# A change to a kernel

A Trainium2 kernel in raw Bass. Each change is traced through the code before it is run; then its result is given, and at the end why.

## The inputs

From the reference program:

~~~python
D_MODEL = 1024
BATCH = 1
SEQ = 256
DEPTH = 2
CHUNK = 64
RMS_EPS = 1e-6
DN_HEADS = 4
DN_DK = 128
DN_DV = 128
DN_CONV = 4
DN_QKV = 2 * DN_HEADS * DN_DK + DN_HEADS * DN_DV
DN_VAL = DN_HEADS * DN_DV
RET_HEADS = 4
RET_DK = 128
RET_DV = 128
RET_QK = RET_HEADS * RET_DK
RET_VAL = RET_HEADS * RET_DV
ROPE_BASE = 10000.0
GN_EPS = 1e-5
POOL_WINDOWS = (2, 4, 8, 16)
POOL_GROUPS = 4
POOL_GROUP = 128
POOL_WIDTH = POOL_GROUPS * POOL_GROUP
N_BRANCH = 3
D_FF = -(-8 * D_MODEL // (3 * 256)) * 256
IN_SIZES = (DN_QKV, DN_VAL, DN_HEADS, DN_HEADS, RET_QK, RET_QK, RET_VAL, RET_VAL, POOL_WIDTH, N_BRANCH * D_MODEL)
D_IN = sum(IN_SIZES)
HEAD_DIM = 64
ROPE_THETA = 10000.0
NORM_EPS = 1e-6
BLOCK = 128
A_HEADS = 6
IDX_HEADS = 8
IDX_DIM = 64
TOPK_MAX = 256
B_GROUPS = ((128, 1), (512, 4), (2048, 16))
B_HEADS_PER_GROUP = 4
B_HEADS = B_HEADS_PER_GROUP * len(B_GROUPS)
C_HEADS = 8
C_KV_HEADS = 2
C_WINDOW = 128
N_BRANCHES = 3
D_FF_2 = 4 * D_MODEL
def setup_inputs(seed=0):
    out = dict(first_inputs(seed))
    for name, value in second_inputs(seed + 1).items():
        if name != "x":
            out[name + "_2"] = value
    return out
def setup_inputs(seed=0):
    import zlib
    import numpy as np
    out = dict(_drawn_inputs(seed))
    spreads = {}
    factors = {'attn_norm_2': 3.274, 'idx_k_norm_2': 5.746, 'sinks_2': 8.0}
    for name, (base, spread) in spreads.items():
        noise = np.random.default_rng([zlib.crc32(name.encode()), seed]).standard_normal(out[name].shape)
        drawn = base * np.exp(spread * noise) if base else spread * noise
        out[name] = __import__('jax').numpy.asarray(drawn.astype(out[name].dtype))
    for name, factor in factors.items():
        out[name] = (out[name] * factor).astype(out[name].dtype)
    return out
~~~

## The kernel

This version passes the check below. Parts that the changes do not touch are left out, as marked.

~~~python
from contextlib import ExitStack
from itertools import chain
import numpy as np
import concourse.bass as bass
from concourse import mybir
F32 = mybir.dt.float32
F32R = mybir.dt.float32r
I32 = mybir.dt.int32
OP = mybir.AluOpType
AF = mybir.ActivationFunctionType
AX = mybir.AxisListType.X
P = 128
T = 256
D = 1024
DEPTH = 2
# ... lines 16 to 20 left out
RING = 4
TAIL = 2
# ... lines 23 to 26 left out
    at = 0
# ... lines 28 to 48 left out
class Job:
    def __init__(self, name, layer, ntile, nk, first, lead=False, tokens=False):
        self.name, self.layer, self.ntile, self.nk = name, layer, ntile, nk
        self.first, self.lead, self.tokens = first, lead, tokens
        self.nchunk = 4 if tokens else ntile * nk // 8
        self.banks = {}
    def steps(self):
        over = 0
        for c in range(self.nchunk):
            if self.lead and c == 0:
                continue
            full = self.ntile if c == self.nchunk - 1 else 8 * (c + 1) // self.nk // 2 * 2
            if self.tokens:
                over, done = 0, [0, 1] if c == self.nchunk - 1 else []
            else:
                done = list(range(over, full, 2))
                over = max(over, full + full % 2)
            yield ([self.first] if self.lead and c == 1 else []) + [self.first + c], done
def plan():
    jobs, at = {}, [0]
    def add(name, layer, ntile, nk, ring=None, lead=False, tokens=False, chunks=None):
        j = jobs[name, layer] = Job(name, layer, ntile, nk, at[0], lead, tokens)
        j.nchunk = chunks or j.nchunk
        at[0] += j.nchunk
        for m0 in range(0, ntile, 1 if tokens else 2):
            j.banks[m0] = next(ring) if ring else m0 // 2
# ... lines 75 to 77 left out
    four = turn(4, 5, 6, 7)
    for L in (0, 1):
# ... lines 80 to 85 left out
        jobs["mix", L] = [next(four), next(four)]
        add("gate0", L, 8, 8, four)
        add("gate1", L, 8, 8, four)
        add("wdn", L, 8, 4, four)
# ... lines 90 to 96 stand in the diff
        five = turn(6, 7, 0, 1, 2)
        add("q2a", L, 11, 8, five, lead=True)
        add("v2a", L, 2, 8, five, tokens=True)
        add("v2b", L, 2, 8, five, tokens=True)
# ... lines 101 to 104 left out
        add("wa", L, 8, 3, two)
        add("gate2", L, 8, 8, two)
# ... lines 107 to 113 stand in the diff
JOBS, NCHUNK = plan()
SHARED = {146 * L + c for L in (0, 1) for c in (4, 8, 12, 51, 54, 57, 60, 63)}
# ... lines 116 to 119 left out
    def up(self, *name, also=None):
        self.n += 1
        for key in (name, also):
            if key:
                assert self.value.setdefault(key, self.n) == self.n, key
        return self.sem, 1
    def now(self):
        assert self.n > 0
        return self.sem, self.n
    def at(self, *name):
        return self.sem, self.value[name] if self.counted else 1
# ... lines 131 to 138 left out
def wide(ap, axis, n):
    shape = list(ap.shape)
    shape.insert(axis, n)
    return ap.unsqueeze(axis).broadcast_to(shape)
def v3(t, n=T):
    return t[:, :].rearrange("p (m t) -> p m t", t=n)
def pair(t, j):
    return t[:, 512 * j:512 * j + 512]
def block(t, b):
    return t[:, 128 * b:128 * b + 128]
def rest(steps):
    for _ in steps:
        pass
# ... lines 152 to 161 left out
def after_step(steps, n, prepare):
    for i, s in enumerate(steps):
        yield s
        if i == n:
            prepare()
# ... lines 167 to 187 stand in the diff
ROPES += [(m, 2, "q2b") for m in range(11, 27, 2)]
def program(nc, ins, out):
    with ExitStack() as ctx:
# ... lines 191 to 201 left out
        hi, lo_v, lo_g, proj = signal("whi"), signal("wlo_dve"), signal("wlo_pool"), signal("proj")
        a_evac, v_evac = signal("evac_act"), signal("evac_dve")
        a_norm, v_norm, g_norm, e_norm = (signal(n) for n in ("norm_act", "norm_dve", "norm_pool", "norm_pe"))
# ... lines 205 to 209 left out
        a_br, v_br, g_br = (signal(n) for n in ("branch_act", "branch_dve", "branch_pool"))
        a_ffn, v_ffn = signal("ffn_act"), signal("ffn_dve")
        at = [16640]
        def sb(name, shape, dt=F32, offset=None):
            n = 4
            for x in shape[1:]:
                n *= x
            if offset is None:
                offset = at[0]
# ... lines 219 to 234 stand in the diff
        assert nslots >= 30, nslots
        area = nc.alloc_sbuf_tensor_at("area", [P, 30 * 1024], F32, offset=region)
        def slot(i, n=1):
            return area[:, 1024 * i:1024 * (i + n)]
        def slot_r(name, i, k):
            return sb(name, [P, k, T], F32R, offset=region + 4096 * i)
        bank = [ctx.enter_context(nc.psum_tensor(f"bank{i}", [P, 512], F32)) for i in range(8)]
        def C(name, table=CONST1):
            o, w = table[name]
            return cst[:, o:o + w]
        def C2(name):
            return C(name, CONST2)
        def Q(name, layer):
            first = layer < DEPTH
# ... lines 249 to 251 left out
        def xp(j):
            return xT[:, 2 * j:2 * j + 2, :].rearrange("p k t -> p (k t)")
        GAIN = {"mixpre0": Q("mixpre", 0), "mixpre1": Q("mixpre", 1), "ffnpre0": Q("ffnpre", 0), "ffnpre1": Q("ffnpre", 1),
# ... lines 255 to 278 left out
        R0, R1 = slot(0, 2), slot(2, 2)
        KZ, ST, RR, OR, SR, O2 = slot(4), slot(5), slot(6, 2), slot(8), slot(9), slot(10)
        PA, PB, PC = slot(25), slot(26), slot(22)
# ... lines 282 to 288 stand in the diff
        AB2, tmp2 = (SM[:, c:c + 16].rearrange("p (s c) -> p s c", s=2) for c in (192, 224))
        AB = SM[:, 192:208].rearrange("p (s c) -> p c s", s=2)
        sm3 = small[:, 0:64].rearrange("p (k c) -> p k c", c=8)
        QF = slot(0, 7)
# ... lines 293 to 320 left out
        def wlo_at(i):
            return (lo_g if i in SHARED else lo_v).at(i)
# ... lines 323 to 428 left out
        def scalar(a):
            table = [None]
            def ln_exp():
# ... lines 432 to 434 left out
            def act(dst, src, fn, scale=1.0, **more):
                if fn in (AF.Exp, AF.Ln):
                    ln_exp()
                elif fn in (AF.Silu, AF.Sigmoid, AF.Sin):
                    table[0] = str(fn)
                return a.activation(dst, src, fn, scale=scale, **more)
            def split(i):
                a.wait_ge(*landed(i))
                if i >= RING:
                    a.wait_ge(*proj.at("used", i - RING))
                a.copy(whi[:, i % RING, :], raw[:, i % RAW, :]).then_inc(*hi.up(i))
# ... lines 446 to 459 left out
            def high(norm, j, *ready):
                a.wait_ge(*ready)
                for k in (2 * j, 2 * j + 1):
                    h = act(hh[:, k, :], xT[:, k, :], AF.Copy, scale=GAIN[norm][:, k:k + 1])
                h.then_inc(*a_norm.up("high", norm, j))
            def square(norm, j):
                act(pair(SQ2, j), xp(j), AF.Square).then_inc(*a_norm.up("square", norm, j))
            def factor(norm, dst=RSB[:, :]):
                b = bank[NORM_BANK[norm]]
                a.wait_ge(*e_norm.at("sum", norm))
# ... lines 470 to 485 stand in the diff
                    square(then, j)
            def delta(L):
                act(hs(be), AB[:, 0:4, :], AF.Exp, scale=-1.0).then_inc(*a_dn.up("eb", L))
                a.wait_ge(*v_dn.at("u", L))
                act(u1, u1, AF.Exp, scale=-1.0).then_inc(*a_dn.up())
                a.wait_ge(*a_dn.now())
                act(u1, u1, AF.Ln, bias=C("one")).then_inc(*a_dn.up("soft", L))
                act(u2, Q("alog", L), AF.Exp).then_inc(*a_dn.up("rate", L))
                yield
                for j in range(4):
                    a.wait_ge(*e_dn.at("sums", L, j))
                    act(pair(SQ, j), bank[j][:, :], AF.Ln, bias=C("eps6")).then_inc(*a_dn.up("log", L, j))
# ... lines 498 to 614 left out
                merge(name, L, 3)
# ... lines 616 to 630 stand in the diff
                U3, A3 = v3(U), v3(QKV)
                def silu(m0):
# ... lines 633 to 635 left out
                    if m0 < 8:
                        a.wait_ge(*a_dn.now())
                        act(SQ[:, c], QKV[:, c], AF.Square).then_inc(*a_dn.up("sq", L, m0))
                def conv(m0):
                    a.wait_ge(*v_evac.at("qkv", L, m0))
                    for m in (m0, m0 + 1):
                        act(A3[:, m, :], U3[:, m, :], AF.Copy, scale=cw[:, m, 3:4]).then_inc(*a_dn.up("tap", L, m))
# ... lines 643 to 648 left out
                def rqk(m0):
                    a.copy(RQK[:, m0 * T:(m0 + 2) * T], copy_of("rqk", L, m0)[:, :]).then_inc(*a_evac.up("rqk", L, m0))
                def rv(m0):
# ... lines 652 to 670 left out
                a.wait_ge(*proj.at("wdn", L, 6))
                branch_high("wret", L, *v_ret.at("out", L))
# ... lines 673 to 680 stand in the diff
                def ffn(m0):
# ... lines 682 to 685 left out
                    a.wait_ge(*v_evac.at("gu", L, m0))
# ... lines 687 to 690 left out
                else:
                    for _ in range(8):
# ... lines 693 to 703 stand in the diff
                    yield 1
# ... lines 705 to 708 left out
            def second(L):
                norm = f"attn{L}"
                def keys():
                    a.wait_ge(*e_rope.at("half", L))
                    dst = REL[:, 256:512]
                    act(dst, bank[3][:, 0:T], AF.Ln, scale=1.0 / 64, bias=C("eps6")).then_inc(*a_rope.up("keylog", L))
                    a.wait_ge(*a_rope.now())
                    act(dst, dst, AF.Exp, scale=-0.5).then_inc(*a_rope.up("keyunit", L))
                def q_evac(name, base):
                    def evac(m0):
                        n = min(2, JOBS[name, L].ntile - m0)
                        m = m0 + base
                        if m == 10:
                            keys()
                        a.copy(QF[:, m * T:(m + n) * T], copy_of(name, L, m0)[:, 0:n * T]).then_inc(*a_evac.up(name, L, m0))
                        if m == 8:
                            a.wait_ge(*v_rope.at("key", L))
                            act(REL[:, 0:T], QF[:, 8 * T:9 * T], AF.Square).then_inc(*a_rope.up("keysquare", L))
# ... lines 727 to 737 left out
                def index(half):
# ... lines 739 to 743 left out
                    for c in range(2):
                        for k in range(4 // per):
                            a.wait_ge(*e_att.at("index", L, half, c, k))
                            act(rel[:, c, k * per:k * per + per, :], bank[2 * c + k][:, 0:per * nk].rearrange("p (n t) -> p n t", t=nk), AF.Relu,
                                scale=0.125 * 8.0 ** -0.5).then_inc(*a_att.up("rel", L, half, c, k))
# ... lines 749 to 782 left out
                def wb_high():
                    a.wait_ge(*proj.at("wa", L, 6))
# ... lines 785 to 789 left out
                def stream(then):
                    def evac(m0):
                        j = m0 // 2
# ... lines 793 to 807 stand in the diff
                    a.copy(FH[:, m0:m0 + 2, :], v3(f)).then_inc(*a_ffn.up("high", L, m0))
                def mlp(m0):
# ... lines 810 to 812 left out
                    a.wait_ge(*v_evac.at("up", L, m0))
                    act(f, f, AF.Square).then_inc(*a_ffn.up("square", L, m0))
                rest(project("up", L, mlp, lambda: factor(f"mlp{L}")))
# ... lines 816 to 822 stand in the diff
            a.wait_ge(s_par, 16)
# ... lines 824 to 835 left out
        def vector(v):
            def tt(dst, x, y, op):
                return v.tensor_tensor(dst, x, y, op)
            def ts(dst, x, s1, s2, op0, op1=None):
                return v.tensor_scalar(dst, x, s1, s2, op0, op1) if op1 else v.tensor_scalar(dst, x, s1, None, op0)
            def stt(dst, x, s, y, op0, op1):
                return v.scalar_tensor_tensor(out=dst, in0=x, scalar=s, in1=y, op0=op0, op1=op1)
            def split(i):
                if i not in SHARED:
                    v.wait_ge(*hi.at(i))
                    tt(wlo[:, i % RING, :], raw[:, i % RAW, :], whi[:, i % RING, :].bitcast(F32), OP.subtract).then_inc(*lo_v.up(i))
            def project(name, L, evac=None, hook=None):
                for chunks, done in JOBS[name, L].steps():
                    for i in chunks:
                        for s in STAGED[i]:
                            split(s)
                    if hook and len(chunks) == 2:
                        hook()
                    for m0 in done:
                        if evac:
                            evac(m0)
                    yield
            def bank_of(name, L, m0):
                return bank[JOBS[name, L].banks[m0]]
            def scaled(name, L, dst):
                def evac(m0):
                    v.wait_ge(*proj.at(name, L, m0))
                    tt(v3(dst[:, m0 * T:(m0 + 2) * T]), v3(bank_of(name, L, m0)), wide(RSB[:, :], 1, 2), OP.mult).then_inc(*v_evac.up(name, L, m0))
                return evac
            def low(norm, j):
                v.wait_ge(*a_norm.at("high", norm, j))
                for k in (2 * j, 2 * j + 1):
                    x = stt(hl[:, k, :], xT[:, k, :], GAIN[norm][:, k:k + 1], hh[:, k, :].bitcast(F32), OP.mult, OP.subtract)
                x.then_inc(*v_norm.up("low", norm, j))
            def factor(norm):
                v.wait_ge(*a_norm.at("factor", norm))
                if norm in BY_TOKEN:
                    w = v3(SQ2[:, 0:T], 128)
# ... lines 874 to 899 stand in the diff
                ts(be, be, 1.0, None, OP.add).then_inc(*v_dn.up())
# ... lines 901 to 904 left out
                ts(u1, a_, -1.0, None, OP.mult).then_inc(*v_dn.up())
# ... lines 906 to 908 left out
                stt(a_, a_, 0.0, u1, OP.max, OP.add).then_inc(*v_dn.up())
# ... lines 910 to 988 left out
                            v.tensor_copy(St, bank[1][:, :]).then_inc(*v_dn.up("S", L, n))
# ... lines 990 to 1052 left out
            def branch(name, L, merged=False):
                gate = BRANCH[name][3]
                def evac(m0):
# ... lines 1056 to 1059 left out
                    if name in FIRST_BRANCH:
                        tt(YY[:, c], b[:, :], gate[:, c], OP.mult).then_inc(*v_evac.up(name, L, m0))
                        return
                    tt(gate[:, c], b[:, :], gate[:, c], OP.mult).then_inc(*v_evac.up(name, L, m0))
                    if m0 == 6:
                        v.wait_ge(*v_evac.now())
                        v.wait_ge(*gated(BRANCH_BEFORE[name], L, m0))
                        tt(YY[:, c], YY[:, c], gate[:, c], OP.add).then_inc(*v_br.up("sum", name, L, m0))
                    if merged and m0:
                        merge(L, m0 // 2 - 1)
                yield from project(name, L, evac)
                if merged:
                    merge(L, 3)
# ... lines 1073 to 1088 stand in the diff
                U3, A3 = v3(U), v3(QKV)
                def conv(m0):
                    scaled("qkv", L, U)(m0)
# ... lines 1092 to 1134 left out
                run(mixers(dn, pooling(L)), fill)
                run(retention(L), fill)
# ... lines 1137 to 1144 stand in the diff
                    v.wait_ge(*a_ffn.at("high", L, i))
                    tt(FL[:, i, :], f_(i)[:, 0:T], FH[:, i, :].bitcast(F32), OP.subtract).then_inc(*v_ffn.up("low", L, i))
                def product(i):
                    v.wait_ge(*a_ffn.at("silu", L, i))
                    tt(f_(i)[:, 0:T], f_(i)[:, 0:T], f_(i)[:, T:2 * T], OP.mult).then_inc(*v_ffn.up("product", L, i))
                def ffn(m0):
                    i = m0 // 2
                    v.wait_ge(*proj.at("gu", L, m0))
                    tt(v3(f_(i)), v3(bank_of("gu", L, m0)), wide(RSB[:, :], 1, 2), OP.mult).then_inc(*v_evac.up("gu", L, m0))
# ... lines 1154 to 1157 left out
                gu = project("gu", L, ffn, lambda: factor(f"ffnpre{L}"))
                if L == 1:
                    for _ in range(8):
# ... lines 1161 to 1168 stand in the diff
                v.wait_ge(s_pos, 16)
                v.tensor_copy(ang, POS[:, 0:T]).then_inc(*v_rope.up())
                v.wait_ge(*v_rope.now())
                v.wait_ge(s_c2, 16)
                ts(ang, ang, C2("inv"), None, OP.mult).then_inc(*v_rope.up())
# ... lines 1174 to 1176 left out
                for name, dst, turn in (("sin", SIN, 0.0), ("cos", COS, 0.25)):
                    ts(n, ang, 1.0 / two_pi, turn, OP.mult, OP.add).then_inc(*v_rope.up())
                    v.wait_ge(*v_rope.now())
                    ts(n, n, big, None, OP.add).then_inc(*v_rope.up())
# ... lines 1181 to 1195 left out
            def second(L):
# ... lines 1197 to 1216 left out
                def q2a(m0):
# ... lines 1218 to 1228 left out
                def q2b(m0):
# ... lines 1230 to 1312 left out
                def gate2(m0):
                    if m0 == 0:
                        v.wait_ge(*v_evac.at("wa", L, 6))
# ... lines 1316 to 1324 left out
                rest(branch("wc", L, merged=True))
                def stream(name, then):
# ... lines 1327 to 1333 stand in the diff
                            low(then, j - 1)
# ... lines 1335 to 1341 stand in the diff
                    v.wait_ge(*a_ffn.at("high", L, m0))
                    tt(FL[:, m0:m0 + 2, :], v3(f_(m0)), FH[:, m0:m0 + 2, :].bitcast(F32), OP.subtract).then_inc(*v_ffn.up("low", L, m0))
                def mlp(m0):
                    v.wait_ge(*proj.at("up", L, m0))
                    stt(v3(f_(m0)), v3(bank_of("up", L, m0)), 0.0, wide(RSB[:, :], 1, 2), OP.max, OP.mult).then_inc(*v_evac.up("up", L, m0))
# ... lines 1347 to 1353 stand in the diff
                        x = stt(xT[:, k, :], xT[:, k, :], Q("final", L)[:, k:k + 1], RS[:, 0:T], OP.mult, OP.mult)
                    x.then_inc(*v_norm.up("out"))
# ... lines 1356 to 1366 left out
        def gpsimd(g):
            def tt(dst, x, y, op):
                return g.tensor_tensor(dst, x, y, op)
            def split(i):
                if i in SHARED:
                    g.wait_ge(*hi.at(i))
                    tt(wlo[:, i % RING, :], raw[:, i % RAW, :], whi[:, i % RING, :].bitcast(F32), OP.subtract).then_inc(*lo_g.up(i))
            def project(name, L, evac=None):
                for chunks, done in JOBS[name, L].steps():
                    for i in chunks:
                        for s in STAGED[i]:
                            split(s)
                    for m0 in done:
                        if evac:
                            evac(m0)
                    yield
            def squares(norm, j):
# ... lines 1384 to 1393 stand in the diff
                tt(v3(LT, 128), v3(MT, 128), wide(lev(s, True), 1, 8), OP.mult).then_inc(*g_dn.up("L", L, s))
            def delta(L):
# ... lines 1396 to 1465 left out
            def branch(name, L):
                gate = BRANCH[name][3]
                def evac(m0):
                    if name not in FIRST_BRANCH and m0 < 6:
                        c = slice(m0 * T, (m0 + 2) * T)
                        g.wait_ge(*v_evac.at(name, L, m0))
# ... lines 1472 to 1479 stand in the diff
            def first(L):
                qkv = project("qkv", L)
# ... lines 1482 to 1488 left out
                fill = chain(*(project(n, L) for n in ("pu", "z", "rqk", "rv", "rg", "gate0", "gate1")), branch("wdn", L),
                             project("gate2", L), branch("wpool", L))
                run(mixers(dn, pooling(L)), fill)
# ... lines 1492 to 1502 stand in the diff
                    f = QF[:, m * T:(m + n) * T]
                    if r == 0:
                        g.wait_ge(*v_rope.at("tables", L))
                    g.wait_ge(*e_rope.at("turned", L, r))
                    tt(v3(f), v3(f), wide(COS if kind == "key" else COSN, 1, n), OP.mult).then_inc(*g_rope.up("cos", L, r))
                def q2a(m0):
# ... lines 1509 to 1513 left out
                def q2b(m0):
# ... lines 1515 to 1529 left out
                fill = chain(project("q2b", L, q2b), flushing(), project("gate0", L), project("gate1", L), branch("wa", L),
                             project("gate2", L), branch("wb", L))
# ... lines 1532 to 1545 stand in the diff
            first(0)
            first(1)
# ... lines 1548 to 1550 left out
        def tensor(e):
            emptied = [None] * 8
            def fresh(b, then):
                if emptied[b]:
                    e.wait_ge(*emptied[b])
                emptied[b] = then
            def mm(ps, x, y, start, stop, skip=False):
                return e.matmul(ps, x, y, start=start, stop=stop, skip_group_check=skip)
            def mm3(ps, i, at, xh, xl, start, stop, skip=False):
                wh, wl = whi[:, i % RING, at:at + 128], wlo[:, i % RING, at:at + 128]
                mm(ps, wh, xh, start, False, skip)
                mm(ps, wh, xl, False, False, skip)
                return mm(ps, wl, xh, False, stop, skip)
# ... lines 1564 to 1572 stand in the diff
                job = JOBS[name, L]
                for chunks, done in job.steps():
                    if len(chunks) == 2:
                        b = job.banks[0]
                        e.wait_ge(*wlo_at(job.first))
                        e.wait_ge(*wlo_at(job.first + 1))
                        fresh(b, leaves(name, L, 0))
                        for j in range(4):
                            e.wait_ge(*ready(j))
# ... lines 1582 to 1609 left out
            def by_token(name, L):
                job = JOBS[name, L]
                for c in range(4):
# ... lines 1613 to 1617 left out
                    for j in range(2):
                        k = 2 * c + j
                        wh, wl = whi[:, i % RING, 512 * j:512 * j + 512], wlo[:, i % RING, 512 * j:512 * j + 512]
                        for s in range(2):
                            ps = bank[job.banks[s]][:, :]
                            xh, xl = hh[:, k, 128 * s:128 * s + 128], hl[:, k, 128 * s:128 * s + 128]
                            mm(ps, xh, wh, k == 0, False)
                            mm(ps, xl, wh, False, False)
                            x = mm(ps, xh, wl, False, k == 7)
                            if j == 1 and c == 3:
                                x.then_inc(*proj.up(name, L, s, also=("used", i) if s else None))
# ... lines 1629 to 1639 stand in the diff
                for k in range(nk - TAIL):
                    e.wait_ge(*ready(k))
                    e.wait_ge(*wlo_at(job.first + k))
                    for m in range(8):
                        x = term(k, m)
                    x.then_inc(*proj.up("used", job.first + k))
                for k in range(nk - TAIL, nk):
                    e.wait_ge(*ready(k))
                    e.wait_ge(*wlo_at(job.first + k))
                for j in range(4):
                    for k in range(nk - TAIL, nk):
                        for m in (2 * j, 2 * j + 1):
# ... lines 1652 to 1658 stand in the diff
                b = NORM_BANK[norm]
                fresh(b, a_norm.at("log", norm))
                for j in (1, 3):
                    e.wait_ge(*g_norm.at("squares", norm, j))
                    for k in range(2):
                        x = mm(bank[b][:, 0:T], C("ones"), pair(SQ2, j)[:, k * T:(k + 1) * T], (j, k) == (1, 0), (j, k) == (3, 1))
                x.then_inc(*e_norm.up("sum", norm))
            def post_sum(norm, j):
                b = NORM_BANK[norm]
                if j == 0:
                    fresh(b, a_norm.at("log", norm))
                e.wait_ge(*a_norm.at("square", norm, j))
                for k in range(2):
                    x = mm(bank[b][:, 0:T], C("ones"), pair(SQ2, j)[:, k * T:(k + 1) * T], (j, k) == (0, 0), (j, k) == (3, 1))
                if j == 3:
                    x.then_inc(*e_norm.up("sum", norm))
            def post(norm):
                return lambda m0: m0 and post_sum(norm, m0 // 2 - 1)
# ... lines 1677 to 1851 left out
            def first(L):
# ... lines 1853 to 1872 left out
                fill = chain(project("pu", L, *h), project("z", L, *h), project("rqk", L, *h), by_token("rv", L), project("rg", L, *h),
                             project("gate0", L, *h), project("gate1", L, *h), branch("wdn", L), project("gate2", L, *h), branch("wpool", L))
                run(mixers(dn, pooling(L)), fill)
# ... lines 1876 to 1889 stand in the diff
                def rope(r):
# ... lines 1891 to 1893 left out
                    else:
                        e.wait_ge(*a_evac.at(kind, L, (m - (11 if kind == "q2b" else 0)) // 2 * 2))
                    fresh(rope_bank(r), v_rope.at("sin", L, r))
                    mm(bank[rope_bank(r)][:, 0:n * T], C2("rot2"), QF[:, m * T:(m + n) * T], True, True).then_inc(*e_rope.up("turned", L, r))
                def q2a(m0):
# ... lines 1899 to 1906 left out
                def q2b(m0):
# ... lines 1908 to 1972 left out
                fill = chain(project("q2b", L, *h, after=q2b), flushing(), project("gate0", L, *h), project("gate1", L, *h), branch("wa", L),
                             project("gate2", L, *h), branch("wb", L))
# ... lines 1975 to 1984 stand in the diff
            first(0)
            first(1)
# ... lines 1987 to 1990 left out
        for engine in engines:
# ... lines 1992 to 2041 left out
    rest = 2.0 * np.pi - 6.28125
# ... lines 2043 to 2081 left out
def pack(order, inputs):
# ... lines 2083 to 2087 left out
    def tiles(a):
        k, m = a.shape[0] // P, a.shape[1] // P
        t = a.reshape(k, P, m, P).transpose(2, 0, 1, 3).reshape(-1, 8, P, P)
        return t.transpose(0, 2, 1, 3).reshape(-1, P, 1024)
    def rows(a):
# ... lines 2093 to 2095 left out
    def make(name, l):
# ... lines 2097 to 2106 left out
        direct = dict(wdn="w_branch_dn", wpool="w_branch_pool", wret="w_branch_ret", wout="w_out", wa="w_a_2", wb="w_b_2", wc="w_c_2",
                      wo="w_o_2", up="w_up_2")
        if name == "down":
            return rows(w["ffn_down"][l] if l < 2 else w["w_down_2"][l - 2])
# ... lines 2111 to 2117 stand in the diff
            return tiles(np.concatenate([c("aq"), c("ak"), c("ak"), c("iq"), c("ik"), c("ik"),
                                         c("ck", 0, 64), c("ck", 0, 64), c("ck", 64, 64), c("ck", 64, 64)], 1))
        if name == "q2b":
# ... lines 2121 to 2188 left out
~~~

## The check

Each version is built for the chip and then run in the instruction-level simulator with its race detector on. The run must end, and the outputs must be finite and agree with the reference within bounds. A version can fail by a data race, a semaphore race, a deadlock, NaN or inf, wrong values, a read of memory that it has not written, or a refusal by the build. The simulator fills memory that was never written with NaN and refuses most reads of bytes that still belong to an earlier tile. The race detector takes semaphore waits and drains, with what follows from them, as order. Queue order serves between TensorE's matmuls and transposes, except in the row-tile case below; on another engine it does not order a compute instruction's write after an earlier compute instruction's read, whatever the distance. It also counts as data races, when nothing orders them, two engines on one PSUM bank and 32-partition quadrant, reads included; two matmuls from different row tiles of one tiling mode into one bank and quadrant; and two Pool instructions in which different Q7 cores both read or both write the same 16 partitions, the cores being counted from each operand's start partition. A wait on an engine's compute instruction covers its earlier compute instructions. Most reads of SBUF or PSUM bytes last written under another tensor's name are refused, padding included.

## Change 1, to the kernel above

~~~diff
--- before.py
+++ after.py
@@ -90,7 +90,7 @@
         add("gate2", L, 8, 8, four)
         add("wpool", L, 8, 4, four)
         add("wret", L, 8, 4, four)
-        add("wout", L, 8, 8, four, lead=True)
+        add("wout", L, 8, 8, chunks=8)
         add("gu", L, 44, 8, four, lead=True)
         add("down", L, 8, 22, chunks=22)
     for L in (2, 3):
@@ -107,7 +107,7 @@
         add("wb", L, 8, 2, two)
         add("wc", L, 8, 4, two)
         four = turn(4, 5, 6, 7)
-        add("wo", L, 8, 8, four, lead=True)
+        add("wo", L, 8, 8, chunks=8)
         add("up", L, 32, 8, four, lead=True)
         add("down", L, 8, 32, chunks=32)
     return jobs, at[0]
@@ -167,21 +167,22 @@
 def late(prepare, steps):
     prepare()
     yield from steps
+BY_ROWS = ("wout", "wo", "down")
 def staged():
     out, n = {}, 2
     for j in (j for j in JOBS.values() if isinstance(j, Job)):
         for c in range(j.nchunk):
             i = j.first + c
-            held = (j.lead and c == 1) or (j.name == "down" and c == j.nchunk - 1)
+            held = (j.lead and c == 1) or (j.name in BY_ROWS and c == j.nchunk - 1)
             upto = min(i + RING - (1 if held else 0), NCHUNK)
             out[i] = list(range(n, upto))
             n = max(n, upto)
     return out
 STAGED = staged()
 NORM_BANK = {"mixpre0": 0, "ffnpre0": 0, "mixpre1": 4, "ffnpre1": 0, "attn2": 4, "mlp2": 0, "attn3": 4, "mlp3": 0,
-             "mixpost0": 0, "ffnpost0": 7, "mixpost1": 0, "ffnpost1": 7, "last": 7}
+             "last": 7}
 BY_TOKEN = ("mixpre0", "mixpre1", "attn2", "attn3")
-ON_ACT = ("rqk", "rv", "wout", "q2a", "q2b", "v2a", "v2b")
+ON_ACT = ("rqk", "rv", "q2a", "q2b", "v2a", "v2b")
 FIRST_BRANCH = ("wdn", "wa")
 BRANCH_BEFORE = {"wpool": "wdn", "wret": "wpool", "wb": "wa", "wc": "wb"}
 ROPES = [(0, 2, "q2a"), (2, 2, "q2a"), (4, 2, "q2a"), (6, 2, "q2a"), (8, 1, "key"), (9, 1, "q2a"), (10, 1, "q2a")]
@@ -219,16 +220,16 @@
                 at[0] += (n + 31) // 32 * 32
             return nc.alloc_sbuf_tensor_at(name, shape, dt, offset=offset)
         xT = sb("xT", [P, 8, T])
-        hh = sb("hh", [P, 8, T], F32R)
-        hl = sb("hl", [P, 8, T], F32R)
         raw = sb("raw", [P, RAW, 1024])
         whi = sb("whi", [P, RING, 1024], F32R)
         wlo = sb("wlo", [P, RING, 1024], F32R)
         cst = sb("cst", [P, N_CONST])
         par = sb("par", [P, N_PAR])
         small = sb("small", [P, N_SMALL])
+        RST = sb("RST", [P, 2])
+        hh = sb("hh", [P, 8, T], F32R)
+        hl = sb("hl", [P, 8, T], F32R)
         RSB = sb("RSB", [P, T])
-        RST = sb("RST", [P, 2])
         SW = sb("SW", [P, 8, 16], F32R)
         region = at[0]
         nslots = (nc.sbuf_usable_end - region) // 4096
@@ -282,7 +283,8 @@
         FH, FL = slot_r("FH", 0, 32), slot_r("FL", 8, 32)
         FT = slot(25, 2)
         COSR, SINR = RF[:, 0:T], RF[:, T:2 * T]
-        SQ2, MG, RS = slot(18, 2), slot(20, 2), slot(22)
+        SQ2, MT2, RS = slot(18, 2), slot(20, 2), slot(22)
+        DIAG, ACC, ACE, RSC = (RS[:, c:c + w] for c, w in ((0, 256), (256, 4), (264, 2), (272, 2)))
         a_, be, g_, eg, kx = (SM[:, 16 * i:16 * i + 8] for i in (0, 1, 2, 4, 5))
         G_, GL = SM[:, 48:56], SM[:, 56:64]
         u1, u2 = SM[:, 128:136], SM[:, 144:152]
@@ -470,16 +472,19 @@
                 act(dst, b[:, 0:T], AF.Ln, scale=1.0 / D, bias=C("eps6")).then_inc(*a_norm.up("log", norm))
                 a.wait_ge(*a_norm.now())
                 act(dst, dst, AF.Exp, scale=-0.5).then_inc(*a_norm.up("factor", norm))
-            def post(norm, name, L):
-                def evac(m0):
-                    b = bank[JOBS[name, L].banks[m0]]
-                    act(pair(SQ2, m0 // 2), b[:, :], AF.Square).then_inc(*a_norm.up("square", norm, m0 // 2))
-                    for m in (m0, m0 + 1):
-                        g = act(MG[:, m * T:(m + 1) * T], b[:, (m - m0) * T:(m - m0 + 1) * T], AF.Copy, scale=GAIN[norm][:, m:m + 1])
-                    g.then_inc(*a_evac.up(name, L, m0))
-                return evac
-            def post_finish(norm, then):
-                factor(norm, RS[:, 0:T])
+            def post_finish(norm, name, L, then):
+                for b in range(4):
+                    h = b // 2
+                    a.wait_ge(*proj.at(name, L, b))
+                    act(pair(SQ2, b), bank[b][:, :], AF.Square, scale=1.0 / 32, accum_out=ACC[:, b:b + 1]).then_inc(*a_norm.up("square", norm, b))
+                    if b % 2:
+                        a.wait_ge(*a_norm.now())
+                        a.wait_ge(*v_norm.at("eps", norm, h))
+                        act(RSC[:, h:h + 1], ACC[:, b:b + 1], AF.Ln, bias=ACE[:, h:h + 1]).then_inc(*a_norm.up())
+                        a.wait_ge(*a_norm.now())
+                        act(RSC[:, h:h + 1], RSC[:, h:h + 1], AF.Exp, scale=-0.5).then_inc(*a_norm.up())
+                        a.wait_ge(*a_norm.now())
+                        act(DIAG[:, 128 * h:128 * h + 128], C("eye"), AF.Copy, scale=RSC[:, h:h + 1]).then_inc(*a_norm.up("diag", norm, h))
                 for j in range(4):
                     high(then, j, *v_norm.at("added", then, j))
                 for j in range(4):
@@ -616,15 +621,13 @@
             def merge(name, L, j):
                 a.wait_ge(*gated(name, L, 2 * j))
                 a.copy(FH[:, 2 * j:2 * j + 2, :], v3(pair(YY, j))).then_inc(*a_br.up("sum", L, j))
-            def down(L, evac, settle):
-                job = JOBS["down", L]
+            def by_rows(name, L, settle={}):
+                job = JOBS[name, L]
                 for k in range(job.nchunk):
                     for i in STAGED[job.first + k]:
                         split(i)
                     if k in settle:
                         settle[k]()
-                for m0 in range(0, 8, 2):
-                    evac(m0)
             def first(L):
                 norm = f"mixpre{L}"
                 cw = Q("conv", L).rearrange("p (m i) -> p m i", i=4)
@@ -673,8 +676,8 @@
                 rest(fill)
                 rest(branch("wret", L, merged=True))
                 ln_exp()
-                rest(project("wout", L, post(f"mixpost{L}", "wout", L)))
-                post_finish(f"mixpost{L}", f"ffnpre{L}")
+                by_rows("wout", L)
+                post_finish(f"mixpost{L}", "wout", L, f"ffnpre{L}")
                 def product(i):
                     a.wait_ge(*v_ffn.at("product", L, i))
                     a.copy(FH[:, i, :], FT[:, 512 * (i % 4):512 * (i % 4) + T]).then_inc(*a_ffn.up("high", L, i))
@@ -693,11 +696,8 @@
                         next(gu)
                     run(positions(), gu)
                     rest(gu)
-                def ffn_out(m0):
-                    a.wait_ge(*proj.at("down", L, m0))
-                    post(f"ffnpost{L}", "down", L)(m0)
-                down(L, ffn_out, {1: lambda: product(21), 3: ln_exp})
-                post_finish(f"ffnpost{L}", "mixpre1" if L == 0 else "attn2")
+                by_rows("down", L, {1: lambda: product(21), 3: ln_exp})
+                post_finish(f"ffnpost{L}", "down", L, "mixpre1" if L == 0 else "attn2")
             def positions():
                 yield 4
                 for name in ("sin", "cos"):
@@ -793,15 +793,9 @@
                         high(then, j, *v_norm.at("added", then, j))
                         square(then, j)
                     return evac
-                def added(name, then):
-                    for chunks, done in JOBS[name, L].steps():
-                        for i in chunks:
-                            for s in STAGED[i]:
-                                split(s)
-                        for m0 in done:
-                            stream(then)(m0)
-                        yield
-                rest(added("wo", f"mlp{L}"))
+                by_rows("wo", L)
+                for m0 in range(0, 8, 2):
+                    stream(f"mlp{L}")(m0)
                 def mlp_high(m0):
                     f = FT[:, 256 * (m0 % 8):256 * (m0 % 8) + 512]
                     a.wait_ge(*a_ffn.at("square", L, m0))
@@ -816,7 +810,9 @@
                 def last(m0):
                     a.wait_ge(*v_norm.at("added", "last", m0 // 2))
                     square("last", m0 // 2)
-                down(L, stream("attn3") if L == 2 else last, {0: lambda: mlp_high(30)})
+                by_rows("down", L, {0: lambda: mlp_high(30)})
+                for m0 in range(0, 8, 2):
+                    (stream("attn3") if L == 2 else last)(m0)
                 if L == 3:
                     factor("last", RS[:, 0:T])
             ln_exp()
@@ -874,26 +870,25 @@
                     tt(w, v3(RSB, 128), wide(C("eye"), 1, 2), OP.mult).then_inc(*v_norm.up())
                     v.wait_ge(*v_norm.now())
                     v.tensor_reduce(RST[:, :], w, AX, OP.add).then_inc(*v_norm.up("turned", norm))
-            def post_finish(norm, then):
-                def times(j):
-                    tt(v3(pair(MG, j)), v3(pair(MG, j)), wide(RS[:, 0:T], 1, 2), OP.mult).then_inc(*v_norm.up())
-                    return v_norm.now()
+            def post_finish(norm, name, L, then):
+                for b in range(4):
+                    v.wait_ge(*proj.at(name, L, b))
+                    v.tensor_copy(pair(MT2, b), bank[b][:, :]).then_inc(*v_norm.up("copied", norm, b))
+                    if b % 2 == 0:
+                        v.wait_ge(*a_norm.at("square", norm, b))
+                        ts(ACE[:, b // 2:b // 2 + 1], ACC[:, b:b + 1], 1e-6, None, OP.add).then_inc(*v_norm.up("eps", norm, b // 2))
                 def add(j):
-                    tt(xp(j), xp(j), pair(MG, j), OP.add).then_inc(*v_norm.up("added", then, j))
-                v.wait_ge(*a_norm.at("factor", norm))
-                w = times(0)
-                v.wait_ge(*w)
+                    v.wait_ge(*e_norm.at("back", norm, j))
+                    for m in (2 * j, 2 * j + 1):
+                        x = stt(xT[:, m, :], bank[j][:, T * (m % 2):T * (m % 2) + T], GAIN[norm][:, m:m + 1], xT[:, m, :], OP.mult, OP.add)
+                    x.then_inc(*v_norm.up("added", then, j))
                 add(0)
-                v.wait_ge(*g_norm.at("scaled", norm, 1))
                 add(1)
                 low(then, 0)
-                w = times(2)
+                add(2)
                 low(then, 1)
-                v.wait_ge(*w)
-                add(2)
+                add(3)
                 low(then, 2)
-                v.wait_ge(*g_norm.at("scaled", norm, 3))
-                add(3)
                 low(then, 3)
             def delta(L):
                 v.wait_ge(*a_dn.at("eb", L))
@@ -1073,16 +1068,13 @@
             def merge(L, j):
                 v.wait_ge(*a_br.at("sum", L, j))
                 tt(FL[:, 2 * j:2 * j + 2, :], v3(pair(YY, j)), FH[:, 2 * j:2 * j + 2, :].bitcast(F32), OP.subtract).then_inc(*v_br.up("merged", L, j))
-            def down(L, evac, settle):
-                job = JOBS["down", L]
+            def by_rows(name, L, settle={}):
+                job = JOBS[name, L]
                 for k in range(job.nchunk):
                     for i in STAGED[job.first + k]:
                         split(i)
                     if k in settle:
                         settle[k]()
-                for m0 in range(0, 8, 2):
-                    if evac:
-                        evac(m0)
             def first(L):
                 norm = f"mixpre{L}"
                 cw = Q("conv", L).rearrange("p (m i) -> p m i", i=4)
@@ -1137,8 +1129,8 @@
                 branch_low("wret", L)
                 rest(fill)
                 rest(branch("wret", L, merged=True))
-                rest(project("wout", L))
-                post_finish(f"mixpost{L}", f"ffnpre{L}")
+                by_rows("wout", L)
+                post_finish(f"mixpost{L}", "wout", L, f"ffnpre{L}")
                 def f_(i):
                     return FT[:, 512 * (i % 4):512 * (i % 4) + 512]
                 def ffn_low(i):
@@ -1161,8 +1153,8 @@
                         next(gu)
                     run(positions(), gu)
                 rest(gu)
-                down(L, None, {0: lambda: ffn_low(20), 1: lambda: product(21), 2: lambda: ffn_low(21)})
-                post_finish(f"ffnpost{L}", "mixpre1" if L == 0 else "attn2")
+                by_rows("down", L, {0: lambda: ffn_low(20), 1: lambda: product(21), 2: lambda: ffn_low(21)})
+                post_finish(f"ffnpost{L}", "down", L, "mixpre1" if L == 0 else "attn2")
             def positions():
                 ang, n = ROPE[:, 0:256], ROPE[:, 256:512]
                 yield 4
@@ -1327,7 +1319,7 @@
                     def evac(m0):
                         j = m0 // 2
                         v.wait_ge(*proj.at(name, L, m0))
-                        tt(xp(j), xp(j), (bank[j] if name == "down" else bank_of(name, L, m0))[:, :], OP.add).then_inc(*v_norm.up("added", then, j))
+                        tt(xp(j), xp(j), bank[j][:, :], OP.add).then_inc(*v_norm.up("added", then, j))
                         if then == "last":
                             return
                         if j:
@@ -1335,7 +1327,9 @@
                         if j == 3:
                             low(then, 3)
                     return evac
-                rest(project("wo", L, stream("wo", f"mlp{L}")))
+                by_rows("wo", L)
+                for m0 in range(0, 8, 2):
+                    stream("wo", f"mlp{L}")(m0)
                 def f_(m0):
                     return FT[:, 256 * (m0 % 8):256 * (m0 % 8) + 512]
                 def mlp_low(m0):
@@ -1347,7 +1341,9 @@
                     if m0:
                         mlp_low(m0 - 2)
                 rest(project("up", L, mlp, lambda: factor(f"mlp{L}")))
-                down(L, stream("down", "attn3" if L == 2 else "last"), {0: lambda: mlp_low(30)})
+                by_rows("down", L, {0: lambda: mlp_low(30)})
+                for m0 in range(0, 8, 2):
+                    stream("down", "attn3" if L == 2 else "last")(m0)
                 if L == 3:
                     v.wait_ge(*a_norm.at("factor", "last"))
                     for k in range(8):
@@ -1384,10 +1380,7 @@
                 if j % 2:
                     g.wait_ge(*a_norm.at("square", norm, j))
                     tt(pair(SQ2, j), pair(SQ2, j), pair(SQ2, j - 1), OP.add).then_inc(*g_norm.up("squares", norm, j))
-            def post_finish(norm, then):
-                g.wait_ge(*a_norm.at("factor", norm))
-                for j in (1, 3):
-                    tt(v3(pair(MG, j)), v3(pair(MG, j)), wide(RS[:, 0:T], 1, 2), OP.mult).then_inc(*g_norm.up("scaled", norm, j))
+            def all_squares(then):
                 for j in range(4):
                     squares(then, j)
             def levels_of(L, s):
@@ -1472,8 +1465,8 @@
                         g.wait_ge(*gated(BRANCH_BEFORE[name], L, m0))
                         tt(YY[:, c], YY[:, c], gate[:, c], OP.add).then_inc(*g_br.up("sum", name, L, m0))
                 yield from project(name, L, evac)
-            def down(L):
-                job = JOBS["down", L]
+            def by_rows(name, L):
+                job = JOBS[name, L]
                 for k in range(job.nchunk):
                     for i in STAGED[job.first + k]:
                         split(i)
@@ -1492,11 +1485,11 @@
                 run(retention(L), fill)
                 rest(fill)
                 rest(branch("wret", L))
-                rest(project("wout", L))
-                post_finish(f"mixpost{L}", f"ffnpre{L}")
+                by_rows("wout", L)
+                all_squares(f"ffnpre{L}")
                 rest(project("gu", L))
-                down(L)
-                post_finish(f"ffnpost{L}", "mixpre1" if L == 0 else "attn2")
+                by_rows("down", L)
+                all_squares("mixpre1" if L == 0 else "attn2")
             def second(L):
                 def rope(r):
                     m, n, kind = ROPES[r]
@@ -1532,14 +1525,12 @@
                 run(attention(index, attend), fill)
                 rest(fill)
                 rest(branch("wc", L))
-                def stream(then):
-                    return lambda m0: squares(then, m0 // 2)
-                rest(project("wo", L, stream(f"mlp{L}")))
+                by_rows("wo", L)
+                all_squares(f"mlp{L}")
                 rest(project("up", L))
-                down(L)
+                by_rows("down", L)
                 if L == 2:
-                    for j in range(4):
-                        squares("attn3", j)
+                    all_squares("attn3")
             for j in range(4):
                 squares("mixpre0", j)
             g.wait_ge(s_head, 16)
@@ -1564,9 +1555,9 @@
             def leaves(name, L, m0):
                 if name == "wo":
                     return v_norm.at("added", f"mlp{L}", m0 // 2)
-                if name == "down" and L > 1:
+                if name == "down":
                     return v_norm.at("added", "attn3" if L == 2 else "last", m0 // 2)
-                return (a_evac if name in ON_ACT or name == "down" else v_evac).at(name, L, m0)
+                return (a_evac if name in ON_ACT else v_evac).at(name, L, m0)
             def stream_ready(norm):
                 return lambda j: v_norm.at("low", norm, j)
             def project(name, L, xh, xl, ready, hook=None, after=None):
@@ -1629,11 +1620,48 @@
                             elif j == 1 and s == 1:
                                 x.then_inc(*proj.up("used", i))
                     yield
-            def down(L, ready, after=None):
-                job = JOBS["down", L]
+            def tokens(name, L, ready, norm, then):
+                job = JOBS[name, L]
+                nk = job.nchunk
+                for b in range(4):
+                    fresh(b, v_norm.at("copied", norm, b))
+                def term(k, b):
+                    i, s, f = job.first + k, 128 * (b // 2), 512 * (b % 2)
+                    wh, wl = whi[:, i % RING, f:f + 512], wlo[:, i % RING, f:f + 512]
+                    xh, xl = FH[:, k, s:s + 128], FL[:, k, s:s + 128]
+                    mm(bank[b][:, :], xh, wh, k == 0, False, True)
+                    mm(bank[b][:, :], xl, wh, False, False, True)
+                    return mm(bank[b][:, :], xh, wl, False, k == nk - 1, True)
+                for k in range(nk):
+                    e.wait_ge(*ready(k))
+                    e.wait_ge(*wlo_at(job.first + k))
+                    if k < nk - TAIL:
+                        for b in range(4):
+                            x = term(k, b)
+                        x.then_inc(*proj.up("used", job.first + k))
+                for b in range(4):
+                    for k in range(nk - TAIL, nk):
+                        x = term(k, b)
+                        if b == 3 and k < nk - 1:
+                            x.then_inc(*proj.up("used", job.first + k))
+                    x.then_inc(*proj.up(name, L, b, also=("used", job.first + nk - 1) if b == 3 else None))
+                for s in range(2):
+                    e.wait_ge(*a_norm.at("diag", norm, s))
+                    e.wait_ge(*v_norm.at("copied", norm, 2 * s + 1))
+                    for j in range(4):
+                        if s == 0:
+                            e.wait_ge(*a_norm.at("square", norm, j))
+                            fresh(j, v_norm.at("added", then, j))
+                        for m in (2 * j, 2 * j + 1):
+                            c = T * (m % 2) + 128 * s
+                            x = mm(bank[j][:, c:c + 128], block(MT2, 8 * s + m), block(DIAG, s), True, True)
+                        if s:
+                            x.then_inc(*e_norm.up("back", norm, j))
+            def by_rows(name, L, ready, after=None):
+                job = JOBS[name, L]
                 nk = job.nchunk
                 for j in range(4):
-                    fresh(j, leaves("down", L, 2 * j))
+                    fresh(j, leaves(name, L, 2 * j))
                 def term(k, m):
                     return mm3(bank[m // 2][:, m % 2 * T:m % 2 * T + T], job.first + k, 128 * m, FH[:, k, :], FL[:, k, :],
                                k == 0 and m % 2 == 0, k == nk - 1, True)
@@ -1652,7 +1680,7 @@
                             x = term(k, m)
                         if j == 3 and k < nk - 1:
                             x.then_inc(*proj.up("used", job.first + k))
-                    x.then_inc(*proj.up("down", L, 2 * j, also=("used", job.first + nk - 1) if j == 3 else None))
+                    x.then_inc(*proj.up(name, L, 2 * j, also=("used", job.first + nk - 1) if j == 3 else None))
                     if after:
                         after(2 * j)
             def norm_sum(norm):
@@ -1876,14 +1904,10 @@
                 run(retention(L), fill)
                 rest(fill)
                 rest(branch("wret", L))
-                post_norm = f"mixpost{L}"
-                rest(project("wout", L, FH, FL, lambda j: v_br.at("merged", L, j), after=post(post_norm)))
-                post_sum(post_norm, 3)
+                tokens("wout", L, lambda k: v_br.at("merged", L, k // 2), f"mixpost{L}", f"ffnpre{L}")
                 norm = f"ffnpre{L}"
                 rest(project("gu", L, hh, hl, stream_ready(norm), lambda: norm_sum(norm)))
-                post_norm = f"ffnpost{L}"
-                down(L, lambda k: v_ffn.at("low", L, k), post(post_norm))
-                post_sum(post_norm, 3)
+                tokens("down", L, lambda k: v_ffn.at("low", L, k), f"ffnpost{L}", "mixpre1" if L == 0 else "attn2")
             def second(L):
                 norm = f"attn{L}"
                 h = hh, hl, stream_ready(norm)
@@ -1975,10 +1999,10 @@
                 run(attention(index, attend), fill)
                 rest(fill)
                 rest(branch("wc", L))
-                rest(project("wo", L, FH, FL, lambda j: v_br.at("merged", L, j)))
+                by_rows("wo", L, lambda k: v_br.at("merged", L, k // 2))
                 norm = f"mlp{L}"
                 rest(project("up", L, hh, hl, stream_ready(norm), lambda: norm_sum(norm)))
-                down(L, lambda k: v_ffn.at("low", L, k // 2 * 2), post("last") if L == 3 else None)
+                by_rows("down", L, lambda k: v_ffn.at("low", L, k // 2 * 2), post("last") if L == 3 else None)
                 if L == 3:
                     post_sum("last", 3)
             e.wait_ge(s_head, 16)
@@ -2111,7 +2135,7 @@
         if l > 1:
             l -= 2
         if name in direct:
-            return tiles(w[direct[name]][l])
+            return (rows if name in BY_ROWS else tiles)(w[direct[name]][l])
         a = w["w_in_2"][l]
         c = lambda n, lo=0, m=None: a[:, S2[n][0] + lo:S2[n][0] + (lo + m if m else S2[n][1])]
         if name == "q2a":
~~~

### Trace

1. Hunks in order.
 - `add("wout", L, 8, 8, chunks=8)` and the same for `wo`: no lead, no ring, so banks m0//2 = 0..3 in place of 4..7.
 - `BY_ROWS` and `held`: staging of the last chunk. `NORM_BANK` loses the post norms; `ON_ACT` loses `wout`.
 - `hh`, `hl`, `RST` change address only.
 - `MG` becomes `MT2` (slots 20, 21); `DIAG, ACC, ACE, RSC` are carved from `RS` (slot 22).
 - Scalar: `post_finish` reads banks 0..3, writes SQ2, ACC, RSC and DIAG; `by_rows` drives staging.
 - Vector: `post_finish` copies banks 0..3 to MT2, writes ACE, adds from the banks to xT.
 - Gpsimd: `post_finish` becomes `all_squares`.
 - Tensor: `leaves`, the new `tokens`, `by_rows`.
 - Packing: `wout` and `wo` through `rows`.

2. Chunk counts. `ntile * nk // 8` gave 8 for 8x8, and `chunks=8` gives 8, so `SHARED` and all `first` values stay. `held` for c = 7 gives `upto = i + 3`. The next job (`gu` or `up`) is a lead job, whose c = 0 then stages up to i + 4. While chunk i is the last, i + 3 needs slot (i + 3) % 4 = (i - 1) % 4, freed by `used` of i - 1. In `tokens` chunk i - 1 (k = nk - 2) is freed at b = 3, `if b == 3 and k < nk - 1`, which depends only on the weights of k = nk - 1. Those are staged earlier. No cycle.

3. Arithmetic of `tokens`. b = 0: s = 0, f = 0; b = 1: s = 0, f = 512; b = 2: s = 128, f = 0; b = 3: s = 128, f = 512. `xh = FH[:, k, s:s + 128]` is stationary, so the output is [token, feature], 512 fp32, one whole bank. `k == 0` on the first product starts each bank; the next two accumulate; k = nk - 1 stops. `rows` supplies chunk k as 128 input rows by 1024 outputs, which suits `whi[..., f:f + 512]`. The k range is 0..7 for `wout` (merged at k // 2) and 0..21 for `down` (low at k). Values are right.

4. Statistic. `Square, scale=1.0 / 32` gives x²/1024, summed into ACC[:, b]. For h = 0: ACE[0] = ACC[0] + 1e-6, then Ln(ACC[1] + ACE[0]), then Exp(-0.5·). That equals rsqrt(mean + eps) per token, tokens being on partitions. DIAG half h = eye · RSC[h]. Same-engine reads have `a.wait_ge(*a_norm.now())` before each, and ACE is waited by `v_norm.at("eps", norm, h)`. The statistic holds.

5. Transpose back. `block(MT2, 8 * s + m)`: MT2 column 512b = 1024·(b // 2) + 512·(b % 2), so block 8s + m is token half s, feature tile m; the last, 15, ends at 2048, the size of two slots. The product with DIAG gives [feature, token] scaled by token. Destination bank j, c = 256·(m % 2) + 128s, covers 0, 256, 128, 384. Each has start and stop; start clears bits but not data, as the Trainium skill's PSUM page states, so the earlier quarter banks survive. `stt(xT[:, m, :], bank[j][...], GAIN[norm][:, m:m + 1], xT, mult, add)` has one PSUM tensor input, which is legal.

6. Who touches banks 0..3 between `proj` and the back product? Scalar:
 `a.wait_ge(*proj.at(name, L, b))`, then `act(pair(SQ2, b), bank[b][:, :], AF.Square, ... accum_out=ACC[:, b:b + 1])`.
 Vector:
 `v.wait_ge(*proj.at(name, L, b))`, then `v.tensor_copy(pair(MT2, b), bank[b][:, :])`.
 Both read all 128 partitions of bank b, and both wait for the same `proj` value.

7. Is anything else ordering those two reads? Trip b = 0: scalar's previous instructions are the splits of `by_rows` and `ln_exp`; then Square of bank 0. Vector's are its splits; then the copy of bank 0. Vector's `v.wait_ge(*a_norm.at("square", norm, b))` stands after the copy, ahead of the ACE `ts`, so it does not hold copy 0. Scalar's first wait on vector is `v_norm.at("eps", norm, h)` in trip b = 1, after Squares 0 and 1 have been issued. So Square 0 and copy 0 are unordered in both directions.

8. Trip b = 1: copy 1 follows `ts` of ACE[0], which followed Square 0; Square 1 follows only Square 0 and `proj` b = 1. Square 1 and copy 1 are again unordered. Trip b = 2: scalar has passed `eps` 0, which covers copy 0 only; copy 2 waits `proj` 2 and nothing about Square 2. Trip b = 3: scalar after `eps` 1 would come after Square 3. Copy 3 follows the wait for Square 2, not Square 3. All four banks are in the same state.

9. Could it be harmless because both are reads? The Trainium skill's PSUM page says ScalarE and VectorE accesses to one bank and quadrant at once raise `PSUM_COLLISION`, read against read included; the check counts that pair as a race. The removed `post` read the bank on scalar alone (Square and two Copies), and vector worked on MG in SBUF, so the old code had no such pair. This is a fault on every schedule, since no wait path exists. It is first met in layer 0 at `mixpost0`, bank 0.

10. Remaining places. Tensor reuse of bank j: `e.wait_ge(*a_norm.at("square", norm, j))` and `fresh(j, ...)` with `copied` cover both readers before the back product writes. `add(j)` waits `back`, raised by the s = 1 matmul of bank j, the last write there. `fresh` of the later user of bank 0 (`norm_sum` of ffnpre) waits `added`. The wait graph has no cycle: squares and copies need only `proj`, `eps` needs Square, `diag` needs `eps`, `back` needs `diag` and `copied`.

11. SQ2: gpsimd's `squares(then, j)` rewrites SQ2; the lines shown wait `square` of `then`. Vector's `added` comes after the Squares of the post norm. Slots 20 to 22 against branch buffers: owners are mostly left out, so nothing is concluded there. `wo` under `by_rows` has only vector reading the bank in `stream`; scalar waits `added` and reads xT, so there is no pair there.

12. Weighing: the arithmetic, staging, waits of the tensor engine and operand kinds hold on the printed lines. The Square and the copy on one bank, both released by `proj`, have no order, so the race detector should report a PSUM bank conflict between scalar and vector at `mixpost0`. The forecast is a data race.

Verdict before the run: it fails with a data race (chance of passing: 4 in 100).

### Result

The version failed with a data race.

~~~text
PsumBankConflict: PSUM bank conflict (core 0): Activation READ(bank0) and the earlier DVE READ(bank0) both use PSUM bank 0, partitions 0-31, and nothing orders them: the earlier instruction is DVE instruction #254 and engine Activation is only synchronized with DVE instructions through #251.
Prior Instruction I-4927 : DVE TensorCopy wait:S[proj]>=80 out=[dt.float32@area_61_set+20480:[[30720, 128], [1, 512]]] in=[dt.float32@bank0_set:[[512, 128], [1, 512]]]  update:S[norm_dve]++1
Current Instruction I-1705 : ACT Activation wait:S[proj]>=80 out=[dt.float32@area_61_set+18432:[[30720, 128], [1, 512]], dt.float32@area_61_set+22784:[[30720, 128], [1, 1]]] in=[dt.float32@bank0_set:[[512, 128], [1, 512]], 0, 0.03125, 0] func=ActivationFunctionType.Square  update:S[norm_act]++1
~~~

## Trying a fix

Steps 6 to 8 of the trace found this fault. DVE I-4927 is the `copied` copy of bank0, and ACT I-1705 is its Square. Both wait only for `S[proj]>=80`, and Activation knows DVE through #251, short of #254. Each Square needs a wait for its bank's copy.

~~~diff
--- before.py
+++ after.py
@@ -476,5 +476,5 @@
                 for b in range(4):
                     h = b // 2
-                    a.wait_ge(*proj.at(name, L, b))
+                    a.wait_ge(*v_norm.at("copied", norm, b))
                     act(pair(SQ2, b), bank[b][:, :], AF.Square, scale=1.0 / 32, accum_out=ACC[:, b:b + 1]).then_inc(*a_norm.up("square", norm, b))
                     if b % 2:
~~~

Each Square now follows the copy of its own bank, and that copy already follows `proj`, so all four pairs are ordered. The wait graph stays free of cycles: copy 1 waits for Square 0, which needs only copy 0, and copy 3 waits for Square 2, which needs copy 2. No count or space changes. The remaining risk is a second fault in slots 20 to 22, whose other owners are partly left out. A pass is likely. Chance of passing: 82 in 100.

The patched version passed the check.

The pass confirms the missing order for the simulator; the patched version was not run on a chip. The patch cures the fault: it replaces one wait in `post_finish`, gives up the overlap of the two reads of one bank and adds no other wait. "Each Square needs a wait for its bank's copy" is too strong: a copy that waits for its bank's Square would order the pair too.

## Why change 1 failed

Two engines on one PSUM bank and quadrant need an order, two reads included. The rule comes from the message and from the Trainium skill's PSUM page; by that page overlapping reads harm a chip too, with `PSUM_COLLISION` and mostly wrong data (not run). Before the change scalar alone read the outputs of `wout`, and of `down` in layers 0 and 1, in `post`; vector worked on `MG` in SBUF.

The trace in hindsight. Steps 6 to 9 decided it and hold. That the failing pair belongs to `mixpost0` is likely; the message names no layer.

Step 2 is false at "While chunk i is the last, i + 3 needs slot (i + 3) % 4": `range(n, upto)` with `upto = i + 3` is empty there, since chunk i - 1 already stages up to i + 2, whose slot is freed by `used` of i - 2. For k = nk - 3 that comes in the main loop of `tokens`. The next job's c = 0 stages i + 3 and i + 4. The step's "depends only on the weights of k = nk - 1" is too strong as well: `tensor` also waits for `ready(nk - 1)`, the `FH` and `FL` of that k, before b = 3. The finding is unaffected. Step 10's "squares and copies need only `proj`" is too strong: copy 1 stands behind vector's wait for Square 0, and Square 2 behind scalar's wait for `eps` 0; there is still no cycle.

Step 11 left open the owners of slots 20 to 22 and the rewriting of `SQ2`. The patched version keeps those slots and passed, which settles both for the simulator. No second fault showed.

To carry over. When a change gives a second engine its own read of a PSUM bank, check that one read is ordered after the other, by a direct wait or through a chain of waits; a shared wait on the producing matmul orders neither, and two reads of one bank and quadrant still collide.
